# Two-layer trunk with latent attention, bidirectional chunked recurrence and gated feed-forward

A Trainium2 kernel in raw Bass, and a series of changes to it. Each change is traced through the code, then its result is given.

The kernel keeps the residual `X` in SBUF and runs `DEPTH` = 2 layers, each with a norm, projections streamed through a three-slot weight ring, attention over head pairs, a chunked recurrence in two directions over `RB` = 4 blocks, and a feed-forward part. Each engine has its own instruction stream in `nc.Block()`: sync loads weights, the tensor engine multiplies into eight PSUM banks, the scalar engine evaluates functions and evacuates banks, and the vector engine and gpsimd do elementwise work. `WORK`, `MIX` and `RS` are shared by phases through overlapping views. Order comes from semaphores, many of them wrapped in `Steps`: an instruction that carries a step raises its list by one, each list starts with a credit of one full round, and `at` and `before` turn a step name and a round into a wait value. A vector-engine prologue reduces the angles for sine and cosine and computes the first modulation columns before the layer loop.

## The inputs

The reference program's inputs, by name, type and shape:

~~~text
x: float32 [1, 512, 1024]
c: float32 [1, 1024]
positions: int32 [1, 512]
ada_w: float32 [2, 1024, 6144]
ada_b: float32 [2, 6144]
w_in: float32 [2, 1024, 2368]
mla_q_norm: float32 [2, 256]
mla_w_uq: float32 [2, 256, 768]
mla_kv_norm: float32 [2, 128]
mla_w_ukv: float32 [2, 128, 1024]
mla_out_norm: float32 [2, 512]
rwkv_mu: float32 [2, 2, 1920]
rwkv_w0: float32 [2, 2, 512]
rwkv_w2: float32 [2, 2, 64, 512]
rwkv_a0: float32 [2, 2, 512]
rwkv_a2: float32 [2, 2, 64, 512]
rwkv_g2: float32 [2, 128, 512]
rwkv_k_k: float32 [2, 512]
rwkv_k_a: float32 [2, 512]
rwkv_r_k: float32 [2, 8, 64]
rwkv_gn_g: float32 [2, 512]
rwkv_gn_b: float32 [2, 512]
w_out: float32 [2, 1024, 1024]
ffn_w_up: float32 [2, 1024, 5632]
ffn_conv_w: float32 [2, 3, 2816]
ffn_conv_b: float32 [2, 2816]
ffn_w_down: float32 [2, 2816, 1024]
final_norm: float32 [1024]
~~~

## The kernel

This version passes the check below. Parts that the changes do not touch are left out, as marked.

~~~python
import numpy as np
import concourse.bass as bass
from concourse import mybir
from contextlib import ExitStack
F32 = mybir.dt.float32
I32 = mybir.dt.int32
U8 = mybir.dt.uint8
ALU = mybir.AluOpType
ACT = mybir.ActivationFunctionType
AX = mybir.AxisListType
P = 128
DM, SEQ, DEPTH = 1024, 512, 2
KD = DM // P
HEADS, NOPE, ROPE, VD = 4, 128, 64, 128
QR, KVR = 256, 128
QB = KVR_B = 2
RW = 512
RB = RW // P
C = 128
NCH = SEQ // C
FF = 2816
NF = FF // P
EPS, GN_EPS, KK_EPS = 1e-6, 64e-5, 1e-12
DECAY = -float(np.exp(-0.5))
SCALE = (NOPE + ROPE) ** -0.5
NPROJ = 19
NTILE = NPROJ + KD
LEVELS = [1, 2, 4, 8, 16, 32, 64]
_SIZES = [("ada_b", 48), ("q_gain", 2), ("kv_gain", 1), ("out_gain", 4), ("mu0", 15), ("mu1", 15),
# ... lines 30 to 35 left out
NPRM = _n
DRV = {"w0h": 0, "a0h": 8, "ka_h": 16, "ka_c": 20, "r_kh": 24, "mu_c": 28}
NDRV = 43
K_ID, K_ONE, K_BD, K_SWAP, K_GF, K_SCAN, K_FREQ, K_SIGN, K_EPS, K_GNEPS, K_KKEPS, K_GAIN = (
    0, 128, 256, 384, 512, 1024, 1536, 1537, 1538, 1539, 1540, 1541)
NCST = 1541 + KD
class Steps:
    def __init__(self, sem, names):
        self.sem, self.names, self.turn = sem, names, 0
        self.index = {n: i for i, n in enumerate(names)}
        assert len(self.index) == len(names)
    def one(self, name):
        assert self.names[self.turn % len(self.names)] == name, (name, self.names[self.turn % len(self.names)])
        self.turn += 1
        return 1
    def at(self, name, rnd):
        return (rnd + 1) * len(self.names) + (self.index[name] + 1)
    def before(self, name, rnd):
        return rnd * len(self.names) + (self.index[name] + 1)
def trunk(nc, x, c, pos, cst, lev, prm, tiles, up, down, ada, mlaw, lora, out):
    ctx = ExitStack()
    with ctx:
        def sb(name, cols, dt=F32):
            return ctx.enter_context(nc.sbuf_tensor(name, [P, cols], dt))
        def steps(name, names):
            return Steps(ctx.enter_context(nc.semaphore(name)), names)
        def sem(name):
            return ctx.enter_context(nc.semaphore(name))
        def view(t, off, *dims):
            n = int(np.prod(dims))
            ap = t[:, off:off + n]
            if len(dims) == 2:
                ap = ap.rearrange("p (a b) -> p a b", a=dims[0])
            if len(dims) == 3:
                ap = ap.rearrange("p (a b c) -> p a b c", a=dims[0], b=dims[1])
            if len(dims) == 4:
                ap = ap.rearrange("p (a b c d) -> p a b c d", a=dims[0], b=dims[1], c=dims[2])
            return ap
        X = sb("x_res", KD * SEQ)
        Y = sb("y_mix", KD * SEQ)
        CST = sb("constants", NCST)
        LEV = sb("level_masks", len(LEVELS) * 2 * P, U8)
        PR = sb("params", NPRM)
        DR = sb("derived", NDRV)
        TRIG = sb("cos_sin", 2 * SEQ)
        RING = sb("proj_weights", 3 * KD * P)
        SQ = sb("squares", 2 * SEQ)
        RS = sb("rstd", 2 * SEQ)
        MODR = sb("mod_raw", 48)
        MOD = sb("mod", 48)
        MIX = sb("mixer_inputs", NF * SEQ)
        WORK = sb("work", 21760)
        PS = [ctx.enter_context(nc.psum_tensor(f"bank{i}", [P, 512], F32)) for i in range(8)]
# ... lines 89 to 99 left out
        def level_mask(s, d, transposed):
            j = 2 * LEVELS.index(s) + (d ^ int(transposed))
            return LEV[:, j * P:(j + 1) * P].unsqueeze(1).to_broadcast([P, NCH, P])
        cos, sin = TRIG[:, 0:SEQ], TRIG[:, SEQ:2 * SEQ]
        ring = [view(RING, s * KD * P, KD, P) for s in range(3)]
        sq = [SQ[:, i * SEQ:(i + 1) * SEQ] for i in range(2)]
        rs = [RS[:, i * SEQ:(i + 1) * SEQ] for i in range(2)]
        R0, K0, V0, KK0, XW, XA, XG, BON, GATE = 0, 4, 8, 12, 16, 17, 18, 19, 20
        mix = lambda i: MIX[:, i * SEQ:(i + 1) * SEQ]
        H = WORK[:, 0:KD * SEQ]
        hk = lambda k: H[:, k * SEQ:(k + 1) * SEQ]
        UPW = [view(WORK, 4096 + i * 2048, KD, 2, P) for i in range(2)]
        DNW = [view(WORK, 8192 + i * NF * P, NF, P) for i in range(2)]
        CV = [WORK[:, 13824 + i * SEQ:13824 + (i + 1) * SEQ] for i in range(2)]
        TH = [WORK[:, 14848 + i * SEQ:14848 + (i + 1) * SEQ] for i in range(2)]
        ADA = [WORK[:, 15872 + i * DM:15872 + (i + 1) * DM] for i in range(2)]
        LEV_IN = WORK[:, 0:len(LEVELS) * 2 * P]
        CACT = WORK[:, 20736:21760]
        RAW = view(WORK, 4096, 4, SEQ)
        LAT = view(WORK, 6144, 3, SEQ)
        MW = WORK[:, 7680:8960]
        KPE = WORK[:, 8960:9472]
        o = 9472
        QN = view(WORK, o, 2, SEQ)
        QPR = WORK[:, o + 1024:o + 1536]
        QPE = WORK[:, o + 1536:o + 2048]
        KN = view(WORK, o + 2048, 2, SEQ)
        VT_A = view(WORK, o + 3072, 4, 2 * P)
        PB = view(WORK, 0, 2, SEQ)
# ... lines 129 to 131 left out
        ZR = [view(WORK, 1024 * d, NCH, 2, C) for d in range(2)]
        BH = [WORK[:, 2048 + 512 * d:2560 + 512 * d] for d in range(2)]
        KH = [WORK[:, 3072 + 512 * d:3584 + 512 * d] for d in range(2)]
        TT = [view(WORK, 2048 + 512 * g, NCH, C) for g in range(4)]
        BT = [view(WORK, 4096 + 512 * d, NCH, P) for d in range(2)]
        KT = [view(WORK, 5120 + 512 * d, NCH, P) for d in range(2)]
        KDD = [WORK[:, 6144 + 512 * d:6656 + 512 * d] for d in range(2)]
        GB = [view(WORK, 7168 + 1024 * g, NCH, 2, C) for g in range(4)]
        GK = [view(WORK, 11264 + 1024 * g, NCH, 2, C) for g in range(4)]
        XX = [view(WORK, 15360 + 512 * g, NCH, C) for g in range(4)]
        XT = [view(WORK, 17408 + 512 * g, NCH, C) for g in range(4)]
        TMP = [WORK[:, 15360 + 512 * i:15872 + 512 * i] for i in range(6)]
        LW, AA, CW, PP, PI, BB = TMP
        VB = WORK[:, 19456:19968]
        VT = view(WORK, 19968, NCH, P)
        RHS = view(RS, 0, 2, P)
        SA = view(RS, 256, 2, P)
        SM = view(RS, 512, 2, P)
        SMD = view(RS, 768, 2, P)
        edges = sb("chunk_edges", 16)
        MID = [edges[:, 4 * d:4 * d + 4] for d in range(2)]
        EM = [edges[:, 8 + 4 * d:12 + 4 * d] for d in range(2)]
        def own(bank, d=None):
            ap = PS[bank][:, :].rearrange("p (d a v) -> p d a v", d=2, a=4)[:, :, 0::3, :]
            return ap if d is None else ap[:, d]
# ... lines 157 to 161 left out
        ring_in = [sem(f"ring_in{i}") for i in range(3)]
        up_in = [sem(f"up_in{i}") for i in range(2)]
        down_in = [sem(f"down_in{i}") for i in range(2)]
        ada_in = [sem(f"ada_in{i}") for i in range(2)]
        mla_in, lora_in, out_done = sem("mla_in"), sem("lora_in"), sem("out_done")
        cact_done, mod_kept = sem("cact_done"), sem("mod_kept")
        x_ready = steps("x_ready", [f"x{k}" for k in range(KD)])
        tile_done = steps("tile_done", [f"t{k}" for k in range(3)])
        ada_done = steps("ada_done", ["a0", "a1"])
        pro_v = steps("pro_v", [f"s{i}" for i in range(17)])
        pro_a = steps("pro_a", ["sin", "cos", "tanh"])
        nrm_a = steps("nrm_a", [f"sq{k}" for k in range(KD)] + ["ln", "rstd"] + [f"h{k}" for k in range(KD)])
        nrm_p = steps("nrm_p", [f"sum{k}" for k in range(KD)])
        nrm_v = steps("nrm_v", [f"h{k}" for k in range(KD)])
        lay_v = steps("lay_v", ["modA", "modA1", "w0h", "kah", "kac", "rkh", "mu01", "muc", "modB", "modB1"])
        in_a = steps("in_a", ["raw0", "raw1", "raw2", "raw3", "xw", "xa", "txw", "xg", "txg"])
        in_v = steps("in_v", ["xw1", "xw2", "xa1", "xa2", "xg1", "xg2", "sxg"])
        rkv_a = steps("rkv_a", ["r", "k", "v"])
        rkv_v = steps("rkv_v", ["r1", "r2", "k1", "k2", "v1", "v2"])
        sta_p = steps("sta_p", [f"s{i}" for i in range(7)] + ["perm"])
        sta_a = steps("sta_a", [f"sq{i}" for i in range(7)] + [f"{w}{i}" for i in range(6) for w in ("ln", "rs")])
# ... lines 183 to 253 left out
        def settle(eng, name):
            eng.sem_inc(passed[name], 1)
        def credit(eng, mine):
            for s in mine:
                eng.sem_inc(s.sem, len(s.names))
        block = ctx.enter_context(nc.Block())
        @block.sync
        def _(sp):
            sp.dma_start(CST[:, :], cst).then_inc(const_in, 16)
            sp.dma_start(LEV_IN.bitcast(I32), lev).then_inc(const_in, 16)
            sp.dma_start(X[:, :].rearrange("p (k t) -> p k t", k=KD), x).then_inc(x_in, 16)
            for s in range(3):
                sp.dma_start(ring[s], tiles[s]).then_inc(ring_in[s], 16)
            def load_tile(l, t, last=False):
                sp.wait_ge(tile_done.sem, l * NTILE + t + (3 + 1))
                sp.dma_start(ring[t % 3], tiles[l * NTILE + t + 3]).then_inc(ring_in[t % 3], 16)
            with sp.Fori(0, DEPTH) as l:
                sp.wait_ge(up_v.sem, up_v.before("a1", l * (NF // 2)))
                sp.dma_start(PR[:, :], prm[l]).then_inc(prm_in, 16)
                for t in range(7):
                    load_tile(l, t)
                with sp.Fori(0, RB) as b:
                    for i in range(3):
                        sp.wait_ge(tile_done.sem, l * NTILE + b * 3 + (7 + i + 4))
                        sp.dma_start(ring[(7 + i) % 3], tiles[l * NTILE + b * 3 + (7 + i + 3)]).then_inc(
                            ring_in[(7 + i) % 3], 16)
                with sp.Fori(0, HEADS // 2) as hp:
                    sp.wait_ge(att_p.sem, att_p.before("v1", l * 2 + hp))
                    sp.wait_ge(rw_p.sem, rw_p.before("GV", l * RB))
                    sp.wait_ge(up_p.sem, up_p.before("v1", l * (NF // 2)))
                    sp.wait_ge(down_p.sem, down_p.before("m1", l * (KD // 2)))
                    sp.dma_start(MW, mlaw[l, hp]).then_inc(mla_in, 16)
                with sp.Fori(0, RB) as b:
                    sp.wait_ge(rw_p.sem, rw_p.before("G", l * RB + b))
                    sp.dma_start(lslot, lora[l, b]).then_inc(lora_in, 16)
                sp.wait_ge(rw_p.sem, rw_p.at("GV", l * RB + RB - 1))
                sp.wait_ge(rw_v.sem, rw_v.at("gn2", l * RB + RB - 1))
                for q in range(2):
                    sp.dma_start(UPW[q], up[l * NF + q]).then_inc(up_in[q], 16)
                for q in range(2):
                    sp.dma_start(DNW[q], down[l * KD + q]).then_inc(down_in[q], 16)
                for t in range(NPROJ, NTILE):
                    if t + 3 >= NTILE:
                        continue
                    load_tile(l, t)
                sp.wait_ge(tile_done.sem, (l + 1) * NTILE + 3)
                for s in range(3):
                    sp.dma_start(ring[s], tiles[(l + 1) * NTILE + s]).then_inc(ring_in[s], 16)
                with sp.Fori(0, NF // 2 - 1) as i:
                    for q in range(2):
                        sp.wait_ge(up_p.sem, up_p.at(f"v{q}", l * (NF // 2) + i))
                        sp.dma_start(UPW[q], up[l * NF + i * 2 + (2 + q)]).then_inc(up_in[q], 16)
                with sp.Fori(0, KD // 2 - 1) as i:
                    for q in range(2):
                        sp.wait_ge(down_p.sem, down_p.at(f"m{q}", l * (KD // 2) + i))
                        sp.dma_start(DNW[q], down[l * KD + i * 2 + (2 + q)]).then_inc(down_in[q], 16)
            for s in range(3):
                sp.wait_ge(ring_in[s], 16 * (DEPTH * NTILE // 3 + 1))
            for k in range(KD):
                sp.wait_ge(x_ready.sem, x_ready.at(f"x{k}", 2 * DEPTH + 1))
                sp.dma_start(out[k], xk(k)).then_inc(out_done, 16)
            sp.wait_ge(out_done, 16 * KD)
        @block.tensor
        def _(pe):
            credit(pe, [tile_done, nrm_p, sta_p, att_p, on_p, rw_p, up_p, down_p])
            mm = pe.matmul
            pe.wait_ge(const_in, 32)
            def norm_sums(n):
                for k in range(KD):
                    pe.wait_ge(nrm_a.sem, nrm_a.at(f"sq{k}", n))
                    mm(PS[7][:, :], ones, sq[k % 2], start=(k == 0), stop=(k == KD - 1)).then_inc(nrm_p.sem, nrm_p.one(f"sum{k}"))
            def project(l, t, bank, rhs, free):
                s = t % 3
                pe.wait_ge(ring_in[s], (l * (NTILE // 3) + (t // 3 + 1)) * 16)
                free()
                for k in range(KD):
                    if t == 0:
                        pe.wait_ge(nrm_a.sem, nrm_a.at(f"h{k}", 2 * l))
                    last = mm(PS[bank][:, :], ring[s][:, k, :], rhs(k), start=(k == 0), stop=(k == KD - 1))
                last.then_inc(tile_done.sem, tile_done.one(f"t{t % 3}"))
            with pe.Fori(0, DEPTH) as l:
# ... lines 335 to 347 left out
                for i in range(7):
                    pe.wait_ge(sta_a.sem, sta_a.at(f"sq{i}", l))
                    bank = (0, 0, 1, 2, 3, 4, 5)[i]
                    mm(PS[bank][:, :], ones if i < 3 else head_ones, sq[i % 2], start=(i != 1),
                       stop=(i != 0)).then_inc(sta_p.sem, sta_p.one(f"s{i}"))
                mm(PS[6][:, :], swap, RAW[:, 3, :], start=True, stop=True).then_inc(sta_p.sem, sta_p.one("perm"))
                with pe.Fori(0, HEADS // 2) as hp:
                    it = l * 2 + hp
# ... lines 356 to 358 left out
                    pe.wait_ge(sta_v.sem, sta_v.at("kkn3", l))
                    pe.wait_ge(sta_a.sem, sta_a.at("rs5", l))
                    pe.wait_ge(att_v.sem, att_v.before("o1", it))
                    pe.wait_ge(att_a.sem, att_a.before("pt7", it))
# ... lines 363 to 366 left out
                    for j, name in enumerate(("kA", "kB")):
                        mm(PS[3 + j][:, :], wkv[:, j * P:(j + 1) * P], LAT[:, 2, :], start=True,
                           stop=True).then_inc(att_p.sem, att_p.one(name))
                    for j in range(2):
                        for u in range(2):
# ... lines 372 to 375 left out
                    pe.wait_ge(att_a.sem, att_a.at("qp", it))
                    mm(PS[7][:, :], swap, QPR, start=True, stop=True).then_inc(att_p.sem, att_p.one("perm"))
                    pe.wait_ge(att_v.sem, att_v.at("rp3", it))
                    pe.wait_ge(att_a.sem, att_a.at("qB", it))
                    for i in range(9):
                        if i < 8:
# ... lines 382 to 386 left out
                            mm(PS[i % 2][:, :], QPE[rows, qb * P:(qb + 1) * P], KPE[rows, :], start=False,
                               stop=True).then_inc(att_p.sem, att_p.one(f"sc{i}"))
                        if i >= 1:
                            j = i - 1
# ... lines 391 to 406 left out
                with pe.Fori(0, RB) as b:
                    it = l * RB + b
                    A, V, Q = (lambda n: pe.wait_ge(rw_a.sem, rw_a.at(n, it))), (lambda n: pe.wait_ge(rw_v.sem, rw_v.at(n, it))), (
                        lambda n: pe.wait_ge(rw_q.sem, rw_q.at(n, it)))
                    def done(ins, name):
                        ins.then_inc(rw_p.sem, rw_p.one(name))
                    pe.wait_ge(lora_in, (it + 1) * 16)
                    pe.wait_ge(on_a.sem, on_a.at("rs", l))
                    pe.wait_ge(rw_a.sem, rw_a.before("grs", it))
                    pe.wait_ge(rw_v.sem, rw_v.before("gn2", it))
# ... lines 417 to 477 left out
                    for s in range(NCH):
                        ch = (s, NCH - 1 - s)
                        rb = 0 if s % 2 == 0 else 4
                        for g in G4:
                            d = g // 2
                            last = mm(PS[rb][:, g * P:(g + 1) * P], GK[g][:, ch[d], 0, :], VT[:, ch[d], :],
                                      start=(g == 0), stop=(s == 0), skip_group_check=True)
                        if s:
                            V("S01" if s == 1 else f"SS{s - 1}")
                            for d in range(2):
                                last = mm(own(rb, d), ZR[d][:, ch[d], 0, :], SM[:, d, :], start=False, stop=True, skip_group_check=True)
                        done(last, f"R{s}")
                        for g in G4:
                            d, e = divmod(g, 2)
                            mm(PS[3][64 * e:64 * e + 64, ch[d] * P:(ch[d] + 1) * P], VT[:, ch[d], e * 64:(e + 1) * 64],
                               GK[g][:, ch[d], 1, :], start=(s == 0 and d == 0), stop=False, skip_group_check=True)
                        if s:
                            for d in range(2):
                                mm(PS[3][:, ch[d] * P:(ch[d] + 1) * P], SM[:, d, :], ZR[d][:, ch[d], 1, :], start=False, stop=False,
                                   skip_group_check=True)
                        A(f"R{s}")
                        if s:
                            V(f"SA{s - 1}")
                        for g in G4:
                            last = mm(PS[1][:, g * P:(g + 1) * P], XT[g][:, ch[g // 2], :], RHS[:, g // 2, :], start=True, stop=True)
                        done(last, f"SA{s}")
                        V(f"SA{s}")
# ... lines 505 to 523 left out
                    def free():
                        if m >= 4:
                            pe.wait_ge(x_ready.sem, x_ready.at(f"x{m - 4}", 2 * l + 1))
# ... lines 527 to 546 left out
                        for j in range(NF):
                            last = mm(PS[4 + q][:, :], DNW[q][:, j, :], mix(j), start=(j == 0), stop=(j == NF - 1))
                        last.then_inc(down_p.sem, down_p.one(f"m{q}"))
            norm_sums(2 * DEPTH)
        @block.scalar
        def _(act):
            credit(act, [pro_a, nrm_a, in_a, rkv_a, sta_a, att_a, on_a, rw_a, up_a])
            F = act.activation
            act.wait_ge(const_in, 32)
            act.wait_ge(pro_v.sem, pro_v.at("s16", 0))
            F(sin, sin, ACT.Sin).then_inc(pro_a.sem, pro_a.one("sin"))
            F(cos, cos, ACT.Sin).then_inc(pro_a.sem, pro_a.one("cos"))
            F(ADA[0], CACT, ACT.Tanh, scale=0.5).then_inc(pro_a.sem, pro_a.one("tanh"))
            act.wait_ge(x_in, 16)
            def norm(n, h=True):
                for k in range(KD):
                    act.wait_ge(x_ready.sem, x_ready.at(f"x{k}", n))
                    if k >= 2:
                        act.wait_ge(nrm_p.sem, nrm_p.at(f"sum{k - 2}", n))
                    F(sq[k % 2], xk(k), ACT.Square).then_inc(nrm_a.sem, nrm_a.one(f"sq{k}"))
                act.wait_ge(nrm_p.sem, nrm_p.at(f"sum{KD - 1}", n))
                F(rs[0], PS[7][:, :], ACT.Ln, bias=k_eps, scale=1.0 / DM).then_inc(nrm_a.sem, nrm_a.one("ln"))
                act.wait_ge(nrm_a.sem, nrm_a.at("ln", n))
                F(rs[1], rs[0], ACT.Exp, scale=-0.5).then_inc(nrm_a.sem, nrm_a.one("rstd"))
                if h is False:
                    return
                for k in range(KD):
                    act.wait_ge(nrm_v.sem, nrm_v.at(f"h{k}", n))
                    F(hk(k), hk(k), ACT.Identity, bias=MOD[:, h + k:h + k + 1]).then_inc(nrm_a.sem, nrm_a.one(f"h{k}"))
            def scaled(bank, dst, j):
                return F(dst, PS[bank][:, :], ACT.Identity, scale=col(DR, DRV["mu_c"] + j))
            with act.Fori(0, DEPTH) as l:
                act.wait_ge(lay_v.sem, lay_v.at("muc", l))
                norm(2 * l, 0)
                for j in range(4):
                    act.wait_ge(tile_done.sem, l * NTILE + (j + 1 + 3))
                    F(RAW[:, j, :], PS[j][:, :], ACT.Identity).then_inc(in_a.sem, in_a.one(f"raw{j}"))
                for j, name in enumerate(("xw", "xa", "xg")):
                    act.wait_ge(tile_done.sem, l * NTILE + (4 + j + 1 + 3))
# ... lines 586 to 596 left out
                for i in range(7):
                    if i >= 2:
                        act.wait_ge(sta_p.sem, sta_p.at(f"s{i - 2}", l))
                    if i < 3:
                        if i == 0:
                            act.wait_ge(in_a.sem, in_a.at("txg", l))
                        src = RAW[:, i, :]
                    else:
                        act.wait_ge(sta_v.sem, sta_v.at(f"kk{i - 3}", l))
                        src = mix(KK0 + i - 3)
                    F(sq[i % 2], src, ACT.Square).then_inc(sta_a.sem, sta_a.one(f"sq{i}"))
                for i in range(6):
                    act.wait_ge(sta_p.sem, sta_p.at(f"s{i + 1}", l))
                    if i:
                        act.wait_ge(sta_a.sem, sta_a.at(f"rs{i - 1}", l))
                    F(rs[0], PS[i][:, :], ACT.Ln, bias=k_eps if i < 2 else k_kkeps,
                      scale=(1.0 / QR, 1.0 / KVR, 1, 1, 1, 1)[i]).then_inc(sta_a.sem, sta_a.one(f"ln{i}"))
                    act.wait_ge(sta_a.sem, sta_a.at(f"ln{i}", l))
                    if i:
                        act.wait_ge(sta_v.sem, sta_v.at(("", "qn1", "kvn", "kkn0", "kkn1", "kkn2")[i], l))
                    F(rs[1], rs[0], ACT.Exp, scale=-0.5).then_inc(sta_a.sem, sta_a.one(f"rs{i}"))
                with act.Fori(0, HEADS // 2) as hp:
                    it = l * 2 + hp
                    act.wait_ge(att_p.sem, att_p.before("pv1", it))
                    for j, (name, dst) in enumerate((("qA", QN[:, 0, :]), ("qB", QN[:, 1, :]), ("qp", QPR))):
                        act.wait_ge(att_p.sem, att_p.at(name, it))
                        F(dst, PS[j][:, :], ACT.Identity, scale=SCALE).then_inc(att_a.sem, att_a.one(name))
                    for i in range(9):
                        if i < 8:
# ... lines 626 to 630 left out
                        if i >= 1:
# ... lines 632 to 634 left out
                            F(PTb[e][:, :, qb * P:(qb + 1) * P], PS[2 + j % 2][:, :].rearrange("p (a b) -> p a b", a=4),
                              ACT.Identity).then_inc(att_a.sem, att_a.one(f"pt{j}"))
                for i in range(4):
                    act.wait_ge(att_v.sem, att_v.at("o1", l * 2 + 1))
# ... lines 639 to 641 left out
                act.wait_ge(on_p.sem, on_p.at("s3", l))
                F(rs[0], PS[6][:, :], ACT.Ln, bias=k_eps, scale=1.0 / (HEADS * VD)).then_inc(on_a.sem, on_a.one("ln"))
                act.wait_ge(on_a.sem, on_a.at("ln", l))
                F(rs[1], rs[0], ACT.Exp, scale=-0.5).then_inc(on_a.sem, on_a.one("rs"))
                with act.Fori(0, RB) as b:
                    it = l * RB + b
                    PEw = lambda n: act.wait_ge(rw_p.sem, rw_p.at(n, it))
                    V = lambda n: act.wait_ge(rw_v.sem, rw_v.at(n, it))
                    Q = lambda n: act.wait_ge(rw_q.sem, rw_q.at(n, it))
                    A = lambda n: act.wait_ge(rw_a.sem, rw_a.at(n, it))
                    def done(ins, name):
                        ins.then_inc(rw_a.sem, rw_a.one(name))
# ... lines 654 to 688 left out
                    for j, s in enumerate(LEVELS[1:]):
                        for g in G4:
                            PEw(f"T{s}{g}")
                            if s > 2:
                                PEw(f"Z{LEVELS[j]}{g}")
                            done(F(TT[g], PS[2 * g][:, :].rearrange("p (a b) -> p a b", a=NCH), ACT.Identity), f"T{s}{g}")
                    for s in range(NCH):
                        PEw(f"R{s}")
                        if s:
                            PEw(f"SA{s - 1}")
                        done(F(RHS.rearrange("p d (e v) -> p d e v", e=2), own(0 if s % 2 == 0 else 4), ACT.Identity), f"R{s}")
                    PEw(f"Y{NCH - 1}")
                    done(F(PP, PS[3][:, :], ACT.Identity), "Yev")
                    V("yc")
                    done(F(sq[0], PP, ACT.Square), "gsq")
                    PEw("GV")
                    done(F(sq[1], PS[6][:, :], ACT.Ln, bias=k_gneps, scale=1.0 / 64), "gln")
                    A("gln")
                    done(F(sq[0], sq[1], ACT.Exp, scale=-0.5), "grs")
                norm(2 * l + 1, 24)
# ... lines 709 to 721 left out
        def _(dve):
            credit(dve, [x_ready, ada_done, pro_v, nrm_v, lay_v, in_v, rkv_v, sta_v, att_v, on_v, rw_v, up_v])
            TSC, TTT, STT = dve.tensor_scalar, dve.tensor_tensor, dve.scalar_tensor_tensor
            dve.wait_ge(const_in, 32)
            dve.wait_ge(ada_in[0], 16)
            dve.wait_ge(ada_in[1], 16)
            two_pi = 2 * np.pi
            p1 = 6.28125
            p2 = float(np.round((two_pi - p1) * 2 ** 21) / 2 ** 21)
            p3 = float(two_pi - p1 - p2)
            turn, magic, limit = float(1 / two_pi), 1.5 * 2 ** 23, 3.1415925
            n = [0]
            def pro(ins):
                ins.then_inc(pro_v.sem, pro_v.one(f"s{n[0]}"))
                dve.wait_ge(pro_v.sem, pro_v.at(f"s{n[0]}", 0))
                n[0] += 1
            ang, rnd = RS[:, 0:SEQ], RS[:, SEQ:2 * SEQ]
            pro(dve.tensor_copy(LEV[:, :], LEV_IN.bitcast(I32)))
            pro(dve.tensor_copy(ang, WORK[:, 19456:19968].bitcast(I32)))
            pro(TSC(ang, ang, CST[:, K_FREQ:K_FREQ + 1], None, ALU.mult))
            for dst, quarter in ((sin, 0.0), (cos, 0.25)):
                pro(TSC(rnd, ang, turn, quarter, ALU.mult, ALU.add))
                pro(TSC(rnd, rnd, magic, None, ALU.add))
                pro(TSC(rnd, rnd, magic, None, ALU.subtract))
                pro(STT(dst, rnd, -p1, ang, ALU.mult, ALU.add))
                pro(STT(dst, rnd, -p2, dst, ALU.mult, ALU.add))
                pro(STT(dst, rnd, -p3, dst, ALU.mult, ALU.add))
                if quarter:
                    TSC(dst, dst, float(np.pi / 2), limit, ALU.add, ALU.min).then_inc(pro_v.sem, pro_v.one("s15"))
                    dve.wait_ge(pro_v.sem, pro_v.at("s15", 0))
                    TSC(dst, dst, -limit, None, ALU.max).then_inc(pro_v.sem, pro_v.one("s16"))
                else:
                    TSC(dst, dst, limit, -limit, ALU.min, ALU.max)
                    n_ = n[0]
                    assert n_ == 9
            dve.wait_ge(pro_a.sem, pro_a.at("tanh", 0))
            TSC(sin, sin, CST[:, K_SIGN:K_SIGN + 1], None, ALU.mult)
            STT(CACT, ADA[0], 1.0, CACT, ALU.add, ALU.mult).then_inc(cact_done, 1)
            dve.wait_ge(cact_done, 1)
            def ada_cols(j, use, rnd):
                if not (isinstance(rnd, int) and rnd == 0):
                    dve.wait_ge(mod_kept, rnd)
                for u in range(2):
                    dve.wait_ge(ada_in[u], (use + 2) * 16)
                    dve.tensor_tensor_reduce(out=ADA[u], in0=ADA[u], in1=CACT, scale=0.5, scalar=0.0, op0=ALU.mult,
                                             op1=ALU.add, accum_out=dots[:, u:u + 1]).then_inc(ada_done.sem, ada_done.one(f"a{u}"))
                dve.wait_ge(ada_done.sem, ada_done.at("a1", rnd))
                dve.tensor_copy(MODR[:, bass.ds(j, 2)] if not isinstance(j, int) else MODR[:, j:j + 2], dots[:, :]).then_inc(
                    mod_kept, 1)
            for j in range(8):
                ada_cols(2 * j, j, j)
# ... lines 773 to 775 left out
            def norm_rows(n, sc):
                dve.wait_ge(nrm_a.sem, nrm_a.at("rstd", n))
                for k in range(KD):
                    STT(hk(k), xk(k), MOD[:, sc + k:sc + k + 1], rs[1], ALU.mult, ALU.mult).then_inc(nrm_v.sem, nrm_v.one(f"h{k}"))
            def shift(bank, dst, j, s, a, b, rnd):
                STT(dst[:, 1:SEQ], PS[bank][:, 0:SEQ - 1], col(PR, j + PRM["mu0"]), dst[:, 1:SEQ], ALU.mult, ALU.add).then_inc(s.sem, s.one(a))
                dve.wait_ge(s.sem, s.at(a, rnd))
                return STT(dst[:, 0:SEQ - 1], PS[bank][:, 1:SEQ], col(PR, j + PRM["mu1"]), dst[:, 0:SEQ - 1], ALU.mult, ALU.add)
            with dve.Fori(0, DEPTH) as l:
                dve.wait_ge(prm_in, (l + 1) * 16)
                dve.wait_ge(mod_kept, l * 24 + 8)
                def lay(ins, name):
                    ins.then_inc(lay_v.sem, lay_v.one(name))
                    dve.wait_ge(lay_v.sem, lay_v.at(name, l))
# ... lines 790 to 804 left out
                dve.wait_ge(in_a.sem, in_a.at("txg", l))
                TSC(mix(XG), mix(XG), 1.0, 0.5, ALU.add, ALU.mult).then_inc(in_v.sem, in_v.one("sxg"))
                with dve.Fori(0, RB) as b:
                    for i, name in enumerate("rkv"):
# ... lines 809 to 812 left out
                ada_cols(46, l * 24 + 23, l * 24 + 23)
                dve.wait_ge(mod_kept, l * 24 + 24)
                lay(TTT(MOD[:, 16:48], MODR[:, 16:48], PR[:, 16:48], ALU.add), "modB")
                lay(TSC(MOD[:, 32:40], MOD[:, 32:40], 1.0, None, ALU.add), "modB1")
                dve.wait_ge(rkv_v.sem, rkv_v.at("v2", l * RB + RB - 1))
                for b in range(RB):
                    TSC(mix(KK0 + b), mix(K0 + b), PR[:, PRM["k_k"] + b:PRM["k_k"] + b + 1], None, ALU.mult).then_inc(
                        sta_v.sem, sta_v.one(f"kk{b}"))
                dve.wait_ge(sta_p.sem, sta_p.at("perm", l))
# ... lines 822 to 824 left out
                TTT(KPE, KT1, KT2, ALU.add).then_inc(sta_v.sem, sta_v.one("kp3"))
                dve.wait_ge(sta_a.sem, sta_a.at("rs0", l))
                for k in range(2):
                    STT(LAT[:, k, :], RAW[:, k, :], PR[:, PRM["q_gain"] + k:PRM["q_gain"] + k + 1], rs[1], ALU.mult, ALU.mult).then_inc(
                        sta_v.sem, sta_v.one(f"qn{k}"))
                dve.wait_ge(sta_a.sem, sta_a.at("rs1", l))
                STT(LAT[:, 2, :], RAW[:, 2, :], PR[:, PRM["kv_gain"]:PRM["kv_gain"] + 1], rs[1], ALU.mult, ALU.mult).then_inc(
                    sta_v.sem, sta_v.one("kvn"))
                for b in range(RB):
                    dve.wait_ge(sta_a.sem, sta_a.at(f"rs{2 + b}", l))
                    TTT(mix(KK0 + b), mix(KK0 + b), rs[1], ALU.mult).then_inc(sta_v.sem, sta_v.one(f"kkn{b}"))
                with dve.Fori(0, HEADS // 2) as hp:
                    it = l * 2 + hp
# ... lines 838 to 850 left out
                    for i in range(9):
                        if i < 8:
                            dve.wait_ge(att_p.sem, att_p.at(f"sc{i}", it))
                            dve.tensor_reduce(nmax[:, i:i + 1], PS[i % 2][:, :], AX.X, ALU.max).then_inc(att_v.sem, att_v.one(f"mx{i}"))
                            dve.wait_ge(att_v.sem, att_v.at(f"mx{i}", it))
                            TSC(nmax[:, i:i + 1], nmax[:, i:i + 1], -1.0, None, ALU.mult).then_inc(att_v.sem, att_v.one(f"nm{i}"))
                        if i >= 1:
                            dve.wait_ge(att_a.sem, att_a.at(f"ex{i - 1}", it))
                            dve.reciprocal(rsum[:, i - 1:i], rsum[:, i - 1:i]).then_inc(att_v.sem, att_v.one(f"rc{i - 1}"))
                        if i in (4, 8):
                            e = i // 4 - 1
                            dve.wait_ge(att_p.sem, att_p.at(f"pv{e}", it))
                            dve.tensor_copy(Y[:, bass.ds(hp * (2 * SEQ) + e * SEQ, SEQ)], PS[4 + e][:, :]).then_inc(
                                att_v.sem, att_v.one(f"o{e}"))
                dve.wait_ge(on_a.sem, on_a.at("rs", l))
                for i in range(4):
                    STT(yk(i), yk(i), PR[:, PRM["out_gain"] + i:PRM["out_gain"] + i + 1], rs[1], ALU.mult, ALU.mult).then_inc(
                        on_v.sem, on_v.one(f"y{i}"))
                with dve.Fori(0, RB) as b:
                    it = l * RB + b
                    PEw = lambda n: dve.wait_ge(rw_p.sem, rw_p.at(n, it))
                    A = lambda n: dve.wait_ge(rw_a.sem, rw_a.at(n, it))
                    Q = lambda n: dve.wait_ge(rw_q.sem, rw_q.at(n, it))
                    V = lambda n: dve.wait_ge(rw_v.sem, rw_v.at(n, it))
                    def done(ins, name):
                        ins.then_inc(rw_v.sem, rw_v.one(name))
# ... lines 877 to 991 left out
            for k in range(KD):
                STT(xk(k), xk(k), CST[:, K_GAIN + k:K_GAIN + k + 1], rs[1], ALU.mult, ALU.mult).then_inc(
                    x_ready.sem, x_ready.one(f"x{k}"))
        @block.gpsimd
        def _(pool):
            credit(pool, [att_q, rw_q])
            pool.dma_start(WORK[:, 19456:19968].bitcast(I32), pos.partition_broadcast(P)).then_inc(ada_in[0], 16)
            pool.dma_start(CACT, c.partition_broadcast(P)).then_inc(ada_in[1], 16)
            def load_ada(layer, j, slot, seq):
                pool.wait_ge(ada_done.sem, seq + 1)
                settle(pool, "pool")
                pool.dma_start(ADA[slot], ada[layer, j]).then_inc(ada_in[slot], 16)
# ... lines 1004 to 1006 left out
            with pool.Fori(0, DEPTH) as l:
# ... lines 1008 to 1010 left out
                with pool.Fori(0, HEADS // 2) as hp:
                    it = l * 2 + hp
                    for i in range(8):
                        pool.wait_ge(att_v.sem, att_v.at(f"rc{i}", it))
                        settle(pool, "pool")
                        pool.tensor_scalar(PB[:, i % 2, :], PB[:, i % 2, :], rsum[:, i:i + 1], None, ALU.mult).then_inc(
                            att_q.sem, att_q.one(f"pn{i}"))
                pool.wait_ge(att_p.sem, att_p.at("pv1", l * 2 + 1))
                settle(pool, "pool")
                with pool.Fori(0, RB) as b:
                    it = l * RB + b
                    PEw = lambda n: (pool.wait_ge(rw_p.sem, rw_p.at(n, it)), settle(pool, "pool"))
                    A = lambda n: (pool.wait_ge(rw_a.sem, rw_a.at(n, it)), settle(pool, "pool"))
                    V = lambda n: (pool.wait_ge(rw_v.sem, rw_v.at(n, it)), settle(pool, "pool"))
                    Q = lambda n: (pool.wait_ge(rw_q.sem, rw_q.at(n, it)), settle(pool, "pool"))
                    TTT = pool.tensor_tensor
                    def done(ins, name):
                        ins.then_inc(rw_q.sem, rw_q.one(name))
# ... lines 1029 to 1062 left out
def _blocks(w, starts, width=P):
    rows = w.shape[0]
    return np.stack([w[:, s:s + width].reshape(rows // P, P, width).transpose(1, 0, 2) for s in starts])
def _columns(v):
    return np.ascontiguousarray(v.reshape(-1, P).T)
def _constants():
# ... lines 1069 to 1073 left out
    cst[i, K_SWAP + (i ^ 32)] = 1
    for d, (strict, incl) in enumerate(((i[None] > i[:, None], i[None] >= i[:, None]),
                                        (i[None] < i[:, None], i[None] <= i[:, None]))):
        cst[:, K_GF + 256 * d:K_GF + 256 * d + P] = strict
        cst[:, K_GF + 256 * d + P:K_GF + 256 * d + 256] = incl
    cst[:, K_SCAN:K_SCAN + SEQ] = np.arange(SEQ) % C != 0
    half = ROPE // 2
    cst[:, K_FREQ] = (np.float32(10000.0) ** (-np.arange(half, dtype=np.float32) / np.float32(half)))[i % half]
    cst[:, K_SIGN] = np.where(i % 64 < 32, -1, 1)
    cst[:, K_EPS], cst[:, K_GNEPS], cst[:, K_KKEPS] = EPS, GN_EPS, KK_EPS
    lev = np.zeros((P, len(LEVELS), 2, P), np.int32)
    for j, s in enumerate(LEVELS):
        low = ((i[:, None] // (2 * s) == i[None] // (2 * s)) & (i[:, None] % (2 * s) >= s) & (i[None] % (2 * s) < s))
        lev[:, j, 0], lev[:, j, 1] = low, low.T
    return cst, lev.reshape(P, -1)
def kernel(**inputs):
    import concourse.bacc as bacc
    from concourse.bass_utils import run_bass_kernel_spmd
    a = {k: np.asarray(v) for k, v in inputs.items()}
    cst, lev = _constants()
    cst[:, K_GAIN:K_GAIN + KD] = _columns(a["final_norm"])
    arrays = {"x_dram": np.ascontiguousarray(a["x"][0].T.reshape(KD, P, SEQ).transpose(1, 0, 2)),
# ... lines 1096 to 1137 left out
    aps = {n: nc.dram_tensor(n, v.shape, mybir.dt.from_np(v.dtype), kind="ExternalInput").ap() for n, v in arrays.items()}
    out = nc.dram_tensor("out_dram", (KD, P, SEQ), F32, kind="ExternalOutput").ap()
# ... lines 1140 to 1145 left out
~~~

## The check

Each version is built for the chip and then run in the instruction-level simulator with its race detector on. The run must end, and the outputs must be finite and agree with the reference within bounds. A version can fail by a data race (a PSUM bank conflict among them), a semaphore race, a deadlock, NaN or inf, wrong values, a read of memory that it has not written, or a refusal by the build. The simulator fills memory that was never written with NaN and refuses most reads of bytes that still belong to an earlier tile.

## Change 1, to the kernel above

This one passes the check and is taken as given; a later change starts from it.

~~~diff
--- before.py
+++ after.py
@@ -490,7 +490,7 @@
                         for g in G4:
                             d, e = divmod(g, 2)
                             mm(PS[3][64 * e:64 * e + 64, ch[d] * P:(ch[d] + 1) * P], VT[:, ch[d], e * 64:(e + 1) * 64],
-                               GK[g][:, ch[d], 1, :], start=(s == 0 and d == 0), stop=False, skip_group_check=True)
+                               GK[g][:, ch[d], 1, :], start=(s == 0 and g == 0), stop=False, skip_group_check=True)
                         if s:
                             for d in range(2):
                                 mm(PS[3][:, ch[d] * P:(ch[d] + 1) * P], SM[:, d, :], ZR[d][:, ch[d], 1, :], start=False, stop=False,
~~~

## Change 2, on top of change 1

~~~diff
--- before.py
+++ after.py
@@ -113,7 +113,6 @@
         CV = [WORK[:, 13824 + i * SEQ:13824 + (i + 1) * SEQ] for i in range(2)]
         TH = [WORK[:, 14848 + i * SEQ:14848 + (i + 1) * SEQ] for i in range(2)]
         ADA = [WORK[:, 15872 + i * DM:15872 + (i + 1) * DM] for i in range(2)]
-        LEV_IN = WORK[:, 0:len(LEVELS) * 2 * P]
         CACT = WORK[:, 20736:21760]
         RAW = view(WORK, 4096, 4, SEQ)
         LAT = view(WORK, 6144, 3, SEQ)
@@ -168,7 +167,7 @@
         x_ready = steps("x_ready", [f"x{k}" for k in range(KD)])
         tile_done = steps("tile_done", [f"t{k}" for k in range(3)])
         ada_done = steps("ada_done", ["a0", "a1"])
-        pro_v = steps("pro_v", [f"s{i}" for i in range(17)])
+        pro_v = steps("pro_v", [f"s{i}" for i in range(16)])
         pro_a = steps("pro_a", ["sin", "cos", "tanh"])
         nrm_a = steps("nrm_a", [f"sq{k}" for k in range(KD)] + ["ln", "rstd"] + [f"h{k}" for k in range(KD)])
         nrm_p = steps("nrm_p", [f"sum{k}" for k in range(KD)])
@@ -260,7 +259,7 @@
         @block.sync
         def _(sp):
             sp.dma_start(CST[:, :], cst).then_inc(const_in, 16)
-            sp.dma_start(LEV_IN.bitcast(I32), lev).then_inc(const_in, 16)
+            sp.dma_start(LEV[:, :], lev).then_inc(const_in, 16)
             sp.dma_start(X[:, :].rearrange("p (k t) -> p k t", k=KD), x).then_inc(x_in, 16)
             for s in range(3):
                 sp.dma_start(ring[s], tiles[s]).then_inc(ring_in[s], 16)
@@ -553,7 +552,7 @@
             credit(act, [pro_a, nrm_a, in_a, rkv_a, sta_a, att_a, on_a, rw_a, up_a])
             F = act.activation
             act.wait_ge(const_in, 32)
-            act.wait_ge(pro_v.sem, pro_v.at("s16", 0))
+            act.wait_ge(pro_v.sem, pro_v.at("s15", 0))
             F(sin, sin, ACT.Sin).then_inc(pro_a.sem, pro_a.one("sin"))
             F(cos, cos, ACT.Sin).then_inc(pro_a.sem, pro_a.one("cos"))
             F(ADA[0], CACT, ACT.Tanh, scale=0.5).then_inc(pro_a.sem, pro_a.one("tanh"))
@@ -736,7 +735,6 @@
                 dve.wait_ge(pro_v.sem, pro_v.at(f"s{n[0]}", 0))
                 n[0] += 1
             ang, rnd = RS[:, 0:SEQ], RS[:, SEQ:2 * SEQ]
-            pro(dve.tensor_copy(LEV[:, :], LEV_IN.bitcast(I32)))
             pro(dve.tensor_copy(ang, WORK[:, 19456:19968].bitcast(I32)))
             pro(TSC(ang, ang, CST[:, K_FREQ:K_FREQ + 1], None, ALU.mult))
             for dst, quarter in ((sin, 0.0), (cos, 0.25)):
@@ -747,13 +745,13 @@
                 pro(STT(dst, rnd, -p2, dst, ALU.mult, ALU.add))
                 pro(STT(dst, rnd, -p3, dst, ALU.mult, ALU.add))
                 if quarter:
-                    TSC(dst, dst, float(np.pi / 2), limit, ALU.add, ALU.min).then_inc(pro_v.sem, pro_v.one("s15"))
-                    dve.wait_ge(pro_v.sem, pro_v.at("s15", 0))
-                    TSC(dst, dst, -limit, None, ALU.max).then_inc(pro_v.sem, pro_v.one("s16"))
+                    TSC(dst, dst, float(np.pi / 2), limit, ALU.add, ALU.min).then_inc(pro_v.sem, pro_v.one("s14"))
+                    dve.wait_ge(pro_v.sem, pro_v.at("s14", 0))
+                    TSC(dst, dst, -limit, None, ALU.max).then_inc(pro_v.sem, pro_v.one("s15"))
                 else:
                     TSC(dst, dst, limit, -limit, ALU.min, ALU.max)
                     n_ = n[0]
-                    assert n_ == 9
+                    assert n_ == 8
             dve.wait_ge(pro_a.sem, pro_a.at("tanh", 0))
             TSC(sin, sin, CST[:, K_SIGN:K_SIGN + 1], None, ALU.mult)
             STT(CACT, ADA[0], 1.0, CACT, ALU.add, ALU.mult).then_inc(cact_done, 1)
@@ -1081,7 +1079,7 @@
     cst[:, K_FREQ] = (np.float32(10000.0) ** (-np.arange(half, dtype=np.float32) / np.float32(half)))[i % half]
     cst[:, K_SIGN] = np.where(i % 64 < 32, -1, 1)
     cst[:, K_EPS], cst[:, K_GNEPS], cst[:, K_KKEPS] = EPS, GN_EPS, KK_EPS
-    lev = np.zeros((P, len(LEVELS), 2, P), np.int32)
+    lev = np.zeros((P, len(LEVELS), 2, P), np.uint8)
     for j, s in enumerate(LEVELS):
         low = ((i[:, None] // (2 * s) == i[None] // (2 * s)) & (i[:, None] % (2 * s) >= s) & (i[None] % (2 * s) < s))
         lev[:, j, 0], lev[:, j, 1] = low, low.T
~~~

The change loads the level masks as `uint8` straight into `LEV`, drops `LEV_IN` with its converting copy, and renumbers the `pro_v` steps to sixteen. Two things are to be checked: whether every reader of `LEV` is ordered behind the `const_in` increment of its load, and whether the credit, increments and waits of `pro_v` agree on sixteen names with `s15` marking the final clamp of `cos`.

`const_in` gains 16 from the load of `CST` and 16 from `sp.dma_start(LEV[:, :], lev)`, so 32 is reached only when both have landed whole. The tensor, scalar and vector bodies each hold `wait_ge(const_in, 32)` ahead of their first compute. The gpsimd's `Fori(0, RB)` loop stands behind `att_p.at("pv1", l * 2 + 1)`, on a list the tensor engine steps only after that same wait. A read of `LEV` on any of them follows its load. `lev` is now `np.uint8` with 7 * 2 * 128 = 1792 columns, the type and width of `LEV`, so the sync queue copies without a cast.

`credit` gives `pro_v` 16. Steps `s0` and `s1` convert and scale the angles, `s2` to `s7` reduce `sin` and leave `n[0]` at the asserted 8, `s8` to `s13` reduce `cos`, and `s14` and `s15` clamp it. These are 16 increments in the order that `one` asserts. The scalar engine waits for 16 + 16 = 32, a value that only the `-limit` clamp of `cos` supplies.

Verdict: it passes the check.

Result: the version passed the check.

## Change 3, to the kernel above

~~~diff
--- before.py
+++ after.py
@@ -553,7 +553,7 @@
             credit(act, [pro_a, nrm_a, in_a, rkv_a, sta_a, att_a, on_a, rw_a, up_a])
             F = act.activation
             act.wait_ge(const_in, 32)
-            act.wait_ge(pro_v.sem, pro_v.at("s16", 0))
+            act.wait_ge(pro_v.sem, pro_v.at("s15", 0))
             F(sin, sin, ACT.Sin).then_inc(pro_a.sem, pro_a.one("sin"))
             F(cos, cos, ACT.Sin).then_inc(pro_a.sem, pro_a.one("cos"))
             F(ADA[0], CACT, ACT.Tanh, scale=0.5).then_inc(pro_a.sem, pro_a.one("tanh"))
~~~

The change makes the scalar engine begin its prologue activations after `pro_v` step `s15` instead of `s16`. Two things are to be checked: whether the last clamp of `sin`, which carries no increment, is finished before the scalar engine's `Sin` on it, and whether the `-limit` clamp of `cos` is ordered before the scalar engine's `Sin` reads and overwrites `cos`.

`TSC(dst, dst, limit, -limit, ALU.min, ALU.max)` on `sin` is issued after `s8` and carries no increment. Behind it on the vector engine come `s9` to `s14`, each followed by a wait for its own increment, and then `s15`. The scalar engine waits for the increment on `s15`, a vector instruction issued after the clamp, and the passing kernel rests on the same queue order, so `Sin` on `sin` reads clamped angles.

For `cos`, `s15` marks the add of pi/2 with the upper clamp; the `max` with `-limit` is the next instruction and carries `s16`. With seventeen names `at("s15", 0)` is 17 + 16 = 33 and `at("s16", 0)` is 34. The vector engine also waits for 33 before that `max`, so one increment releases both engines. The scalar engine then issues `Sin` on `sin` and `Sin` on `cos` with no further wait. The second reads and overwrites the 512 columns of `TRIG` that the `max` is still entitled to read and write: a data race.

Verdict: it fails with a data race.

Result: the version failed with a data race.

~~~text
RaceCondition: Single-core race (core 0)
READ(cos_sin) without proper synchronization with prior op WRITE(cos_sin) which is DVE instruction #18, but this READ is only synchronized with DVE instructions through #17.
Prior Instruction I-2955 : DVE TensorScalarPtr wait:S[pro_v]>=33 out=[dt.float32@cos_sin_set:[[1024, 128], [1, 512]]] in=[dt.float32@cos_sin_set:[[1024, 128], [1, 512]], -3.1415925] op0=AluOpType.max reverse0=False op1=AluOpType.bypass reverse1=False apply_transpose=False is_tensor_scalar_addr=False is_scalar_tensor_tensor=False is_tensor_tensor_scan=False negate_second_output=False  update:S[pro_v]++1
Current Instruction I-1966 : ACT Activation out=[dt.float32@cos_sin_set:[[1024, 128], [1, 512]]] in=[dt.float32@cos_sin_set:[[1024, 128], [1, 512]], 0, 1, 0] func=ActivationFunctionType.Sin  update:S[pro_a]++1
~~~

## Change 4, on top of change 2

~~~diff
--- before.py
+++ after.py
@@ -606,8 +606,6 @@
                     F(sq[i % 2], src, ACT.Square).then_inc(sta_a.sem, sta_a.one(f"sq{i}"))
                 for i in range(6):
                     act.wait_ge(sta_p.sem, sta_p.at(f"s{i + 1}", l))
-                    if i:
-                        act.wait_ge(sta_a.sem, sta_a.at(f"rs{i - 1}", l))
                     F(rs[0], PS[i][:, :], ACT.Ln, bias=k_eps if i < 2 else k_kkeps,
                       scale=(1.0 / QR, 1.0 / KVR, 1, 1, 1, 1)[i]).then_inc(sta_a.sem, sta_a.one(f"ln{i}"))
                     act.wait_ge(sta_a.sem, sta_a.at(f"ln{i}", l))
@@ -695,7 +693,7 @@
                         PEw(f"R{s}")
                         if s:
                             PEw(f"SA{s - 1}")
-                        done(F(RHS.rearrange("p d (e v) -> p d e v", e=2), own(0 if s % 2 == 0 else 4), ACT.Identity), f"R{s}")
+                        done(F(RHS, PS[0 if s % 2 == 0 else 4][:, 0:256].rearrange("p (a b) -> p a b", a=4), ACT.Identity), f"R{s}")
                     PEw(f"Y{NCH - 1}")
                     done(F(PP, PS[3][:, :], ACT.Identity), "Yev")
                     V("yc")
@@ -757,8 +755,6 @@
             STT(CACT, ADA[0], 1.0, CACT, ALU.add, ALU.mult).then_inc(cact_done, 1)
             dve.wait_ge(cact_done, 1)
             def ada_cols(j, use, rnd):
-                if not (isinstance(rnd, int) and rnd == 0):
-                    dve.wait_ge(mod_kept, rnd)
                 for u in range(2):
                     dve.wait_ge(ada_in[u], (use + 2) * 16)
                     dve.tensor_tensor_reduce(out=ADA[u], in0=ADA[u], in1=CACT, scale=0.5, scalar=0.0, op0=ALU.mult,
~~~

The change removes the `sta_a` wait before each `Ln` into `rs[0]` and the `mod_kept` wait in `ada_cols`, and fills `RHS` from columns 0 to 255 of the bank instead of through `own`. Two things are to be checked: whether each overwrite of `rs[0]` and `dots` stays behind the preceding read, and whether `RHS` receives each direction's own head blocks in its layout.

`F(rs[1], rs[0], ACT.Exp, scale=-0.5)` reads `rs[0]`, and the next pass's `Ln` overwrites it behind only `sta_p` step `s{i + 1}`, which follows a `Square` and not that `Exp`. That overwrite is unordered. For `dots`, `ada_cols(0, 0, 0)` ends with a `tensor_copy` that reads both columns and raises `mod_kept`. `ada_cols(2, 1, 1)` then waits only for `ada_in[0]` at (1 + 2) * 16 = 48, a load gated by `ada_done`, which the reductions raise. No semaphore links the copy to the reduction that writes `dots[:, 0:1]`.

`own` takes columns 0–63 and 192–255 for direction 0, and 256–319 and 448–511 for direction 1. The new source is 0–255, so `RHS[:, 1]` receives group 1 and direction 1 is lost: wrong values.

The `dots` fault comes first: the other two sit in the layer loop, where the scalar engine awaits `lay_v`, itself behind `mod_kept` at 8. On a chip VectorE's strict FIFO would start the copy first, but the race detector requires a semaphore and reports a data race.

Verdict: it fails with a data race.

Result: the version failed with a data race.

~~~text
RaceCondition: Single-core race (core 0)
WRITE(ada_dots) without proper synchronization with prior op READ(ada_dots) which is DVE instruction #24, but this WRITE is only synchronized with DVE instructions through #23.
Prior Instruction I-2948 : DVE TensorCopy wait:S[ada_done]>=4 out=[dt.float32@mod_raw_set:[[48, 128], [1, 2]]] in=[dt.float32@ada_dots_set:[[2, 128], [1, 2]]]  update:S[mod_kept]++1
Current Instruction I-2950 : DVE TENSOR_TENSOR_REDUCE wait:S[ada_in0]>=48 out=[dt.float32@work_set+15872:[[21760, 128], [1, 1024]], dt.float32@ada_dots_set:[[2, 128], [1, 1]]] in=[dt.float32@work_set+15872:[[21760, 128], [1, 1024]], dt.float32@work_set+20736:[[21760, 128], [1, 1024]], 0, 0.5] isa_opcode=174 verify=True op_name=TENSOR_TENSOR_REDUCE rd1_en=True subdim=0 shape=CustomDveShape.TTSS imm2=0.0 row=1 perf_max=0 stateful=False 
~~~
